# A change to a kernel

A Trainium2 kernel in raw Bass. Each change is traced through the code before it is run; then its result is given, and at the end why.

## The inputs

From the reference program:

~~~python
D_MODEL = 1024
BATCH = 1
SEQ = 1024
DEPTH = 1
CHUNK = 64
EPS = 1e-6
GDN_HEADS = 8
GDN_DK = 64
GDN_DV = 64
CONV_K = 4
GDN_QK = GDN_HEADS * GDN_DK
GDN_V = GDN_HEADS * GDN_DV
GDN_CONV_W = 2 * GDN_QK + GDN_V
FOX_HEADS = 8
FOX_DH = 64
FOX_W = FOX_HEADS * FOX_DH
Q_BLOCK = 128
N_BRANCH = 2
SPLIT_SIZES = (GDN_CONV_W, GDN_V, GDN_HEADS, GDN_HEADS,
               FOX_W, FOX_W, FOX_W, FOX_W, FOX_HEADS,
               N_BRANCH * D_MODEL)
D_IN = sum(SPLIT_SIZES)
kernel_name = "hybrid_gdn_fox_gated_merge"
_drawn_inputs = setup_inputs
def setup_inputs(seed: int = 0) -> dict:
    key = jax.random.key(seed)
    ks = jax.random.split(key, 20)
    f32 = jnp.float32
    nrm = lambda k, shape, scale: jax.random.normal(k, shape, f32) * scale
    gain = lambda k, shape: 1.0 + 0.02 * jax.random.normal(k, shape, f32)
    dt = jnp.exp(jax.random.uniform(ks[5], (DEPTH, GDN_HEADS), f32,
                                    math_log(0.001), math_log(0.1)))
    return {
        'x': jax.random.normal(ks[0], (BATCH, SEQ, D_MODEL), f32),
        'norm_w': gain(ks[1], (DEPTH, D_MODEL)),
        'w_in': nrm(ks[2], (DEPTH, D_MODEL, D_IN), D_MODEL ** -0.5),
        'gate_b': nrm(ks[3], (DEPTH, N_BRANCH * D_MODEL), 0.02),
        'conv_w': nrm(ks[4], (DEPTH, CONV_K, GDN_CONV_W), CONV_K ** -0.5),
        'a_log': jnp.log(jax.random.uniform(ks[6], (DEPTH, GDN_HEADS), f32, 1.0, 16.0)),
        'dt_bias': dt + jnp.log(-jnp.expm1(-dt)),
        'gdn_norm_w': gain(ks[7], (DEPTH, GDN_DV)),
        'f_bias': 2.0 + 0.1 * jax.random.normal(ks[8], (DEPTH, FOX_HEADS), f32),
        'fox_qn_w': gain(ks[9], (DEPTH, FOX_DH)),
        'fox_kn_w': gain(ks[10], (DEPTH, FOX_DH)),
        'fox_on_w': gain(ks[11], (DEPTH, FOX_DH)),
        'w_up_gdn': nrm(ks[12], (DEPTH, GDN_V, D_MODEL), GDN_V ** -0.5),
        'w_up_fox': nrm(ks[13], (DEPTH, FOX_W, D_MODEL), FOX_W ** -0.5),
        'w_out': nrm(ks[14], (DEPTH, D_MODEL, D_MODEL), D_MODEL ** -0.5),
        'final_norm_w': gain(ks[15], (D_MODEL,)),
    }
def setup_inputs(seed=0):
    import zlib
    import numpy as np
    out = dict(_drawn_inputs(seed))
    spreads = {}
    factors = {'norm_w': 3.235,
     'gate_b': 8.0,
     'gdn_norm_w': 8.0,
     'f_bias': 3.153,
     'fox_qn_w': 8.0,
     'fox_kn_w': 8.0,
     'fox_on_w': 8.0,
     'final_norm_w': 2.86}
    for name, (base, spread) in spreads.items():
        noise = np.random.default_rng([zlib.crc32(name.encode()), seed]).standard_normal(out[name].shape)
        drawn = base * np.exp(spread * noise) if base else spread * noise
        out[name] = __import__('jax').numpy.asarray(drawn.astype(out[name].dtype))
    for name, factor in factors.items():
        out[name] = (out[name] * factor).astype(out[name].dtype)
    return out
~~~

## The kernel

This version passes the check below. Parts that the changes do not touch are left out, as marked.

~~~python
import math
from contextlib import ExitStack
import concourse.bass as bass
from concourse import mybir
F32 = mybir.dt.float32
F32R = mybir.dt.float32r
I32 = mybir.dt.int32
ALU = mybir.AluOpType
ACT = mybir.ActivationFunctionType
ds = bass.ds
P = 128
HALF = 512
# ... lines 13 to 15 left out
DH = 64
C = 64
LN_SCALE = -0.5 * math.log(64.0)
def program(nc, x, norm_w, w_in, gate_b, conv_w, a_log, dt_bias, gdn_norm_w, f_bias,
            fox_qn_w, fox_kn_w, fox_on_w, w_up_gdn, w_up_fox, w_out, final_norm_w, out):
    _, S, D = x.shape
    H = a_log.shape[1]
    KT = D // P
    NT = S // P
# ... lines 25 to 54 left out
    with ctx:
        def sem(name):
            return ctx.enter_context(nc.semaphore(name))
        def sb(name, shape, dt=F32, where=ctx):
            return where.enter_context(nc.sbuf_tensor(name, shape, dt))
        pj = ctx.enter_context(nc.psum_tensor("pj", [P, 2, HALF], F32))
        pa = ctx.enter_context(nc.psum_tensor("pa", [P, 2, HALF], F32))
        pb = ctx.enter_context(nc.psum_tensor("pb", [P, 2, HALF], F32))
        pc = ctx.enter_context(nc.psum_tensor("pc", [P, 2, HALF], F32))
# ... lines 64 to 72 left out
        eps_t = vecs[:, 0:1]
# ... lines 74 to 100 left out
        def project(pe, n, slot, half, k, banks=2):
# ... lines 102 to 143 left out
        at = att[:, :].rearrange("p (x a i) -> p x a i", x=2 * NT, a=PAIRS)
# ... lines 145 to 215 left out
        ROWS = 2 * 32 + H
# ... lines 217 to 254 left out
        with nc.Block() as block:
# ... lines 256 to 408 left out
            def _(act):
# ... lines 410 to 413 left out
                def stats(t):
# ... lines 415 to 419 left out
                    nc.scalar.activation(stat[:, t:t + 1], stat[:, t:t + 1], ACT.Ln, bias=eps_t,
                                         scale=1.0 / D).then_inc(rstd_step, 1)
# ... lines 422 to 447 left out
                def take_rows(half):
                    act.wait_ge(pj_done, 2 * half + 1)
                    nc.scalar.activation(u_row[0:ROWS, HALF * half:HALF * half + HALF], (pj, pc)[half][0:ROWS, 0], ACT.Identity,
                                         bias=bias_s[0:ROWS], scale=sgn[0:ROWS]).then_inc(pj_free, 1)
# ... lines 452 to 527 left out
                for n in range(1, N_CONV + 1):
# ... lines 529 to 541 left out
                    if n == 8:
# ... lines 543 to 546 left out
                        nc.scalar.activation(glv[:, :], mq[:, 0, C - 1:C], ACT.Exp).then_inc(tokq_done, 1)
# ... lines 548 to 551 left out
                    if n == 12:
                        act.wait_ge(r_done, 5)
                        act.wait_ge(tok_mm, 1)
                        nc.scalar.activation(tokq[:, 0], rr[:, 2], ACT.Exp).then_inc(er_exp, 1)
                    silu_act(n)
                def tile_operands(t):
                    act.wait_ge(k_turned, t + 1)
                    for x in (2 * t, 2 * t + 1):
                        for p in range(PAIRS):
                            last = nc.scalar.activation(ktail[:, x, p], pa[:, p // 2, chunk_cols(2 * (x % 2) + p % 2)], ACT.Copy,
                                                        scale=tok3[:, 1, x, p:p + 1])
# ... lines 563 to 580 left out
                def z_exp(p):
# ... lines 582 to 586 left out
                    nc.scalar.activation(ebuf[:, :], zg[:, p], ACT.Exp, scale=-1.0).then_inc(zexp_done, 1)
                def z_sigmoid(p):
                    act.wait_ge(zg_step, 2 * p + 1)
                    nc.scalar.activation(ebuf[:, :], ebuf[:, :], ACT.Ln).then_inc(zexp_done, 1)
                    act.wait_ge(zexp_done, 3 * p + 2)
                    nc.scalar.activation(ebuf[:, :], ebuf[:, :], ACT.Exp, scale=-1.0).then_inc(zexp_done, 1)
                def o_norms(t):
                    o_t, sq_t, rs_t = (buf[:, :, tok_cols(t)] for buf in (qt, vt, kt))
                    act.wait_ge(ossq_mm, t + 1)
                    nc.scalar.activation(rs_t, o_banks(t)[:, 0].rearrange("p (a c) -> p a c", c=P), ACT.Ln, bias=eps_t,
                                         scale=1.0 / DH).then_inc(ors_done, 1)
                    act.wait_ge(ors_done, 2 * t + 1)
                    nc.scalar.activation(rs_t, rs_t, ACT.Exp, scale=-0.5).then_inc(ors_done, 1)
# ... lines 600 to 604 left out
                for t in range(NT):
# ... lines 606 to 616 left out
                    nc.scalar.activation(by_bank(qt[:, :, tok_cols(t)]), o_banks(t)[:, :, 0:2 * P].rearrange("p g (a c) -> p g a c", c=P),
                                         ACT.Copy).then_inc(o_out, 1)
                    act.wait_ge(o_out, 2 * t + 1)
                    nc.scalar.activation(vt[:, :, tok_cols(t)], qt[:, :, tok_cols(t)], ACT.Square).then_inc(o_out, 1)
# ... lines 621 to 626 left out
            def _(dve):
                nc.vector.memset(vecs[:, :], 0.0).then_inc(vec_step, 1)
                dve.wait_ge(vec_step, 1)
                nc.vector.memset(eps_t, EPS).then_inc(vec_step, 1)
# ... lines 631 to 641 left out
                def scaled(t):
# ... lines 643 to 645 left out
                    nc.vector.scalar_tensor_tensor(xs[:, t % 4], xt[:, t], stat[:, t:t + 1], nw_bc,
                                                   ALU.mult, ALU.mult).then_inc(xs_done, 1)
# ... lines 648 to 674 left out
                nc.vector.tensor_tensor(bias_s, bias_raw, sgn, ALU.mult).then_inc(vec_step, 1)
                dve.wait_ge(row_act, 1)
                nc.vector.tensor_scalar(coef, coef, -1.0, None, ALU.mult).then_inc(vec_step, 1)
                nc.vector.tensor_scalar(fox_nw["q"], fox_nw["q"], -(DH ** -0.5), None, ALU.mult).then_inc(vec_step, 1)
# ... lines 679 to 681 left out
                def row_sums():
                    dve.wait_ge(row_act, 4)
                    nc.vector.scalar_tensor_tensor(sp_row[0:ROWS], u_row[0:ROWS], 0.0, e_row[0:ROWS], ALU.max, ALU.add).then_inc(row_dve, 1)
                    dve.wait_ge(row_dve, 1)
                    nc.vector.tensor_scalar(sp_row[0:ROWS], sp_row[0:ROWS], coef[0:ROWS], None, ALU.mult).then_inc(row_dve, 1)
                    dve.wait_ge(row_dve, 2)
                    nc.vector.tensor_tensor_scan(crow[0:ROWS], keep_row[0:ROWS], sp_row[0:ROWS], 0.0, ALU.mult, ALU.add).then_inc(row_dve, 1)
                def conv(n):
                    dve.wait_ge(pj_free, 2 * n + 4)
                    y = qkv[:, TILE_M[n]]
                    for d in range(CONV):
# ... lines 693 to 695 left out
                        if d == 0:
                            nc.vector.tensor_scalar(y, src, tap, None, ALU.mult).then_inc(conv_step, 1)
                        else:
                            dve.wait_ge(conv_step, CONV * (n - 1) + d)
                            nc.vector.scalar_tensor_tensor(y, src, tap, y, ALU.mult, ALU.add).then_inc(conv_step, 1)
# ... lines 701 to 703 left out
                    nc.vector.tensor_scalar(ebuf[:, :], ebuf[:, :], LN_MAX, 1.0, ALU.min, ALU.add).then_inc(silu_step, 1)
# ... lines 705 to 712 left out
                    nc.vector.tensor_tensor(y, y, ebuf[:, :], ALU.mult).then_inc(silu_step, 1)
                done = [0]
                def substitute(count):
                    for _ in range(count):
# ... lines 717 to 720 left out
                        part = tmp[:, 0:j * w].rearrange("p (c i) -> p c i", i=w)
                        dve.wait_ge(m_step, 2 * j - 1)
                        nc.vector.tensor_tensor(part, tm[:, j:j + 1, j + 1:C].broadcast_to([P, j, w]),
                                                tm[:, 0:j, j:j + 1].broadcast_to([P, j, w]), ALU.mult).then_inc(m_step, 1)
                        dve.wait_ge(m_step, 2 * j)
                        nc.vector.tensor_tensor(tm[:, 0:j, j + 1:C], tm[:, 0:j, j + 1:C], part, ALU.add).then_inc(m_step, 1)
# ... lines 727 to 731 left out
                for n in range(1, N_CONV + 1):
                    conv(n)
                    if n == 7:
# ... lines 735 to 737 left out
                        nc.vector.scalar_tensor_tensor(rr[:, 0], mq[:, 2], -0.5, mq[:, 1], ALU.mult, ALU.add).then_inc(r_done, 1)
                        nc.vector.scalar_tensor_tensor(rr[:, 1], mq[:, 2], 0.5, mq[:, 0], ALU.mult, ALU.add).then_inc(r_done, 1)
                        dve.wait_ge(r_done, 1)
                        nc.vector.tensor_tensor(rr[:, 0], rr[:, 0], mq[:, 0], ALU.add).then_inc(r_done, 1)
                    if n == 8:
                        dve.wait_ge(tokq_done, 4)
                        nc.vector.tensor_scalar(glr[:, 0], glr[:, 0], glv[:, :], None, ALU.mult).then_inc(tokq_done, 1)
# ... lines 745 to 749 left out
                    if n == 11:
                        dve.wait_ge(mq_loaded, 64)
                        nc.vector.scalar_tensor_tensor(rr[:, 2], mq[:, 3], -0.5, mq[:, 0], ALU.mult, ALU.add).then_inc(r_done, 1)
                        dve.wait_ge(r_done, 4)
                        nc.vector.tensor_scalar(rr[:, 2], rr[:, 2], LN_SCALE, None, ALU.add).then_inc(r_done, 1)
                dve.wait_ge(dk_exp, 2)
                dve.wait_ge(kk_loaded, 16)
                nc.vector.scalar_tensor_tensor(tm, tm, -1.0, dk, ALU.mult, ALU.mult).then_inc(m_step, 1)
                def tile_scores(t):
# ... lines 759 to 761 left out
                    nc.vector.tensor_tensor(scores, pb[:, :, 0:PAIRS * C].rearrange("p g (x i) -> p g x i", x=2), scores,
                                            ALU.mult).then_inc(at_done, 1)
                def scale_q(t):
                    dve.wait_ge(er_loaded[t % 2], 32 * (t // 2) + 32)
                    dve.wait_ge(kq_mm, t + 1)
                    nc.vector.tensor_tensor(qt[:, :, tok_cols(t)], qt[:, :, tok_cols(t)], er_slot(t),
                                            ALU.mult).then_inc(qg_done, 1)
# ... lines 769 to 791 left out
                def chunk(t, c):
# ... lines 793 to 796 left out
                    nc.vector.tensor_tensor(s_dec, now, gl[:, x].unsqueeze(2).broadcast_to([P, PAIRS, DH]),
                                            ALU.mult).then_inc(s_decay, 1)
# ... lines 799 to 801 left out
                    nc.vector.tensor_tensor(from_keys, pb[:, 0, 0:PAIRS * DH].rearrange("p (a d) -> p a d", d=DH),
                                            tok3[:, 0, x].unsqueeze(2).broadcast_to([P, PAIRS, DH]),
                                            ALU.mult).then_inc(r_step, 1)
# ... lines 805 to 811 left out
                    nc.vector.tensor_tensor(by_bank(after), by_bank(s_dec),
                                            pb[:, :, S_COL:S_COL + 2 * DH].rearrange("p g (a d) -> p g a d", d=DH),
                                            ALU.add).then_inc(s_done, 1)
                def z_plus(p):
                    dve.wait_ge(zexp_done, 3 * p + 1)
                    nc.vector.tensor_scalar(ebuf[:, :], ebuf[:, :], LN_MAX, 1.0, ALU.min, ALU.add).then_inc(zg_step, 1)
                def z_gate(p):
                    dve.wait_ge(zexp_done, 3 * p + 3)
                    nc.vector.scalar_tensor_tensor(zg[:, p], zg[:, p], gdn_nw, ebuf[:, :], ALU.mult,
                                                   ALU.mult).then_inc(zg_step, 1)
                def o_scale(t):
                    o_t = qt[:, :, tok_cols(t)]
                    dve.wait_ge(ors_done, 2 * t + 2)
                    nc.vector.tensor_tensor(o_t, o_t, kt[:, :, tok_cols(t)], ALU.mult).then_inc(o_normed, 1)
# ... lines 826 to 858 left out
            def _(pe):
# ... lines 860 to 869 left out
                def project_half(n, half):
# ... lines 871 to 875 left out
                    if (n, half) == (0, 0):
                        part = slice(0, 2 * P)
                        for k in range(KT):
                            nc.tensor.matmul(o[:, part], w_hi[:, 0, k, used], h_hi[:, k, part], start=(k == 0), stop=False)
                            nc.tensor.matmul(o[:, part], w_hi[:, 0, k, used], h_lo[:, k, part], start=False, stop=False)
                            nc.tensor.matmul(o[:, part], w_lo[:, 0, k, used], h_hi[:, k, part], start=False, stop=(k == KT - 1))
                        pe.wait_ge(h_done, 2 * 4 + 2)
                        cols = slice(2 * P, 4 * P)
# ... lines 884 to 907 left out
                def head_sums(n, src):
# ... lines 909 to 912 left out
                    for half in range(2):
                        for p in range(PAIRS):
                            last = nc.tensor.matmul(pa[32 * p:32 * p + 32, half], sel[:, :],
                                                    src[:, p, HALF * half:HALF * half + HALF], start=True, stop=True)
# ... lines 917 to 1023 left out
                def from_values(t, c):
# ... lines 1025 to 1028 left out
                    for p in range(PAIRS):
                        for b in range(2):
# ... lines 1031 to 1034 left out
                            outs = nc.tensor.matmul(o_banks(t)[half_rows(1 - b), p // 2, chunk_cols(2 * (p % 2) + c)], vt[rows, p, cols],
                                                    at[rows, x, p], start=False, stop=True, skip_group_check=True)
# ... lines 1037 to 1064 left out
        with ExitStack() as late:
            ohl = sb("ohl", [P, KT, 2, D], F32R, where=late)
            fn_bc = sb("fn_bc", [P, D], where=late)
            fstat = sb("fstat", [P, 2, 3], where=late)
        st = ctx.enter_context(ExitStack())
        mst = sb("mst", [P, HALF], where=st)
        gate = sb("gate", [P, HALF], where=st)
# ... lines 1072 to 1076 left out
        usq = sb("usq", [P, HALF], where=st)
        fk = sb("fk", [P, S], where=st)[:, :]
        fac = sb("fac", [P, HALF], where=st)
        lift = sb("lift", [P, HALF], F32R, where=st)
# ... lines 1081 to 1091 left out
        gates = sb("gates", [P, 4, HALF], where=st)
# ... lines 1093 to 1096 left out
        weight = [[fa[:, 2 + n, HALF * b:HALF * b + HALF] for b in range(2)] for n in range(2)]
        total = [[fa[:, 4 + n, HALF * b:HALF * b + HALF] for b in range(2)] for n in range(2)]
        merged = fa
        rbc, rbc_k = rv[:, 0], rv[:, 1]
        gate_b1, mst_b1 = fa[:, 5, 0:HALF], fa[:, 6, 0:HALF]
# ... lines 1102 to 1111 left out
        xo = w_raw[:, :, :, :].rearrange("p a k n -> p a (k n)")
        m_hi, m_lo = h_hi, h_lo
        banks = (pj, pa, pb, pc)
# ... lines 1115 to 1165 left out
        up2_read = sem("up2_read")
        wo_loaded = [sem("wo_loaded0"), sem("wo_loaded1")]
        o_hi_done = sem("o_hi_done")
        o_ready = sem("o_ready")
        m_hi_done = sem("m_hi_done")
        m_ready = sem("m_ready")
        xo_loaded = [sem("xo_loaded0"), sem("xo_loaded1")]
# ... lines 1173 to 1178 stand in the diff
        EARLY = 2
        SLOTS = 12
        PER = SLOTS + 1
        UNITS = 2 * SLOTS
        STEPS = PER * PAIRS
        TAIL = 4
        AHEAD = 32
# ... lines 1186 to 1214 left out
        def half_cols(h):
            return slice(HALF * h, HALF * h + HALF)
        def head_rows(hh):
            return slice(DH * hh, DH * hh + DH)
# ... lines 1219 to 1224 left out
        def max_piece(i):
            if i < 4:
                return i, slice(0, P * i + P)
            b = 4 + (i - 4) // 2
            return b, slice(HALF * (i % 2), HALF if i % 2 == 0 else P * b + P)
        def span_of(v):
            h, j = slot(v)
            return slice(max(0, P * j - HALF * h), HALF)
# ... lines 1233 to 1242 left out
        with nc.Block() as block:
            @block.sync
            def _(sp):
# ... lines 1246 to 1258 left out
                def load_fox(dst, part, p, loaded):
                    row = (part * PAIRS + p) * P
# ... lines 1261 to 1266 left out
                def norm_rows(p):
                    sp.wait_ge(frow_act, 2 * p + 2)
                    for hh in range(2):
                        sp.dma_start(fr_dram[p, hh].rearrange("t (f s) -> (t f) s", f=2),
                                     rbc[hh:P:32, 0:HALF]).then_inc(frow_stored, 16)
# ... lines 1272 to 1282 left out
                def store_y(p, h):
                    sp.wait_ge(yb_done, 2 * p + h + 1)
                    sp.dma_start(y_dram[P * p:P * p + P, half_cols(h)], u_buf[:, half_cols(h)]).then_inc(y_stored[h], 16)
# ... lines 1286 to 1345 left out
                def load_x(t):
                    if t >= 2:
                        sp.wait_ge(final_done, 2 * (t - 2) + 2)
                    sp.dma_start(xo[:, t % 2], x[0, P * t:P * t + P, :]).then_inc(xo_loaded[t % 2], 16)
                load_wo(2)
                load_wo(3)
                sp.wait_ge(w_ready, N3 + GATE_TILES)
                load_x(0)
                load_x(1)
                sp.wait_ge(up2_read, 2 * KT)
                sp.dma_start(fn_bc[:, :], final_norm_w.partition_broadcast(P)).then_inc(fn_loaded, 16)
                for k in range(4, KT):
# ... lines 1358 to 1363 stand in the diff
                pool.wait_ge(const_made, 1)
                nc.gpsimd.affine_select(mst[:, 0:P], mst[:, 0:P], pattern=[[-1, P]], base=0, channel_multiplier=1,
                                        compare_op=ALU.is_ge, fill=-NEG).then_inc(const_made, 1)
                def load_c(p):
                    for hh in range(2):
                        if p:
                            pool.wait_ge(m_read[hh], reads_through(p - 1, SLOTS - 1))
# ... lines 1371 to 1374 left out
            def _(act):
                def squares(p, n, src, loaded):
# ... lines 1377 to 1383 left out
                    nc.scalar.activation(dst, src, ACT.Square).then_inc(fsq_done, 1)
                def row_norms(p):
                    act.wait_ge(fsum_mm, p + 1)
                    act.wait_ge(f_normed, 2 * p)
                    nc.scalar.activation(rbc[:, 0:HALF], side_bank, ACT.Ln, bias=eps_t, scale=1.0 / DH).then_inc(frow_act, 1)
                    act.wait_ge(frow_act, 2 * p + 1)
                    nc.scalar.activation(rbc[:, 0:HALF], rbc[:, 0:HALF], ACT.Exp, scale=-0.5).then_inc(frow_act, 1)
                def high_part(p, n):
# ... lines 1392 to 1396 left out
                    nc.scalar.activation(dst, src, ACT.Copy).then_inc(qk_hi, 1)
                def split_w_hi(tile):
# ... lines 1399 to 1401 left out
                    nc.scalar.activation(w_hi[:, slot], w_raw[:, 0], ACT.Copy).then_inc(w_hi_done, 1)
                def split_up_hi(tile):
# ... lines 1404 to 1409 left out
                    nc.scalar.activation(up_hi[:, tile % 2], up_source(tile), ACT.Copy).then_inc(up_hi_done, 1)
                def gate_exp(v, psum, dst):
                    act.wait_ge(pj_done, 2 * N3 + v + 1)
                    nc.scalar.activation(dst, psum, ACT.Exp, bias=ngb[:, v // 2:v // 2 + 1], scale=-1.0).then_inc(pj_free, 1)
                def sigmoid(v, buf):
                    act.wait_ge(gate_plus, v + 1)
                    nc.scalar.activation(buf, buf, ACT.Ln).then_inc(gate_act, 1)
                    act.wait_ge(gate_act, 2 * v + 1)
                    nc.scalar.activation(buf, buf, ACT.Exp, scale=-1.0).then_inc(gate_act, 1)
# ... lines 1419 to 1421 left out
                def store_m(v):
                    act.wait_ge(up_free, v + 1)
                    act.dma_start(m_dram[P * (v // 2):P * (v // 2) + P, half_cols(v % 2)],
                                  mst_b1 if v == 1 else mst[:, :]).then_inc(m_stored, 16)
                def weights(p, v):
# ... lines 1427 to 1435 left out
                    for hh in range(2):
# ... lines 1437 to 1439 left out
                        nc.scalar.activation(dst[:, cols], bank(u, hh)[:, cols], ACT.Exp, bias=ccol[:, col:col + 1],
                                             scale=-1.0).then_inc(p_exp[hh], 1)
                def take_out(p, h):
# ... lines 1443 to 1448 left out
                    nc.scalar.activation(u_buf[:, half_cols(h)], pv_bank, ACT.Copy).then_inc(usq_done, 1)
                    if n:
                        act.wait_ge(ss_mm, n)
                    nc.scalar.activation(usq[:, :], pv_bank, ACT.Square).then_inc(usq_done, 1)
                def sum_square(n):
# ... lines 1454 to 1456 left out
                    nc.scalar.activation(fac[:, :], side_bank, ACT.Square, scale=math.sqrt(EPS)).then_inc(den_sq, 1)
                def out_norm(n):
                    act.wait_ge(ss_mm, n + 1)
                    nc.scalar.activation(fac[:, :], side_bank, ACT.Ln, scale=1.0 / DH).then_inc(t_act, 1)
                    act.wait_ge(t_act, 2 * n + 1)
                    nc.scalar.activation(fac[:, :], fac[:, :], ACT.Exp, scale=-0.5).then_inc(t_act, 1)
                def values_out(p, h):
# ... lines 1464 to 1466 left out
                    nc.scalar.activation(v_tok[:, 4 * h:4 * h + 4], side_bank.rearrange("p (t d) -> p t d", d=P),
                                         ACT.Copy).then_inc(v_out, 1)
                def ya_high(k):
                    nc.scalar.activation(ya_hi[:, k], zg[:, k], ACT.Copy).then_inc(ya_hi_done, 1)
# ... lines 1471 to 1484 left out
                for hh in range(2):
                    nc.scalar.activation(identr[head_rows(hh), :], ident[head_rows(hh), head_rows(hh)], ACT.Copy)
                    nc.scalar.activation(mask_swap[head_rows(hh), :], mst[head_rows(1 - hh), 0:P], ACT.Copy)
                nc.scalar.activation(maskr[:, :], mst[:, 0:P], ACT.Copy).then_inc(const_made, 2)
                nc.scalar.activation(onesr[:, :], ones[:, :], ACT.Copy).then_inc(const_made, 1)
                act.wait_ge(c_turned, 1)
                nc.scalar.activation(ccol[:, 0:H * NT], side_bank[:, 0:H * NT], ACT.Copy, scale=-1.0).then_inc(const_made, 1)
# ... lines 1492 to 1497 left out
                for g in range(STEPS + TAIL):
                    p, s = divmod(g, PER)
                    v = s - 1
                    if g < STEPS and s:
# ... lines 1502 to 1507 left out
                        if v == 3:
                            act.wait_ge(z_act, 3 * p + 2)
                            nc.scalar.activation(fv, fv, ACT.Exp, scale=-1.0).then_inc(z_act, 1)
# ... lines 1511 to 1524 left out
                    if g < STEPS:
                        if v == 2 and p:
                            out_norm(2 * p - 1)
                        if v == 1:
                            act.wait_ge(fz_loaded, 16 * p + 16)
                            act.wait_ge(v_turned, 2 * p + 2)
                            nc.scalar.activation(fv, fz, ACT.Exp, scale=-1.0).then_inc(z_act, 1)
                        if v == 2:
                            act.wait_ge(z_step, 2 * p + 1)
                            nc.scalar.activation(fv, fv, ACT.Ln).then_inc(z_act, 1)
# ... lines 1535 to 1552 left out
                def out_high(k):
                    act.wait_ge(wo_loaded[k % 2], 16 * (k // 2 + 1))
                    nc.scalar.activation(ohl[:, k, 0], wo_raw[:, k % 2], ACT.Copy).then_inc(o_hi_done, 1)
# ... lines 1556 to 1559 left out
                for i in range(KT + 1):
# ... lines 1561 to 1563 left out
                    if i == 0:
                        act.wait_ge(up_done, 2 * KT)
                        for k in range(PAIRS):
# ... lines 1567 to 1570 left out
                            nc.scalar.activation(yb_hi[:, k], yb_raw[k], ACT.Copy).then_inc(yb_hi_done, 1)
# ... lines 1572 to 1585 left out
                        out_high(i - 2)
                act.wait_ge(pj_done, 2 * N3 + 4 * KT)
                for k in range(KT):
                    act.wait_ge(up2_read, 2 * k + 2)
                    nc.scalar.activation(m_hi[:, k], merged[:, k], ACT.Copy).then_inc(m_hi_done, 1)
                    if k == EARLY:
                        act.wait_ge(up_done, 4 * KT)
# ... lines 1593 to 1599 stand in the diff
                        if t:
                            act.wait_ge(fsq2_done, 5 * t)
                        else:
                            act.wait_ge(m_ready, KT)
                            act.wait_ge(o_ready, KT)
                        nc.scalar.activation(merged[:, 0, half_cols(half)], xo[:, s, half_cols(half)], ACT.Square,
                                             accum_out=fstat[:, s, half:half + 1]).then_inc(fsq2_done, 1)
                        if half == 0:
                            act.wait_ge(fsq2_done, 5 * t + 1)
                            nc.scalar.activation(fstat[:, s, 2:3], fstat[:, s, 0:1], ACT.Identity, bias=eps_t,
                                                 scale=1.0 / D).then_inc(fsq2_done, 1)
                    act.wait_ge(fsq2_done, 5 * t + 3)
                    nc.scalar.activation(fstat[:, s, 1:2], fstat[:, s, 1:2], ACT.Ln, bias=fstat[:, s, 2:3],
                                         scale=1.0 / D).then_inc(fsq2_done, 1)
                    act.wait_ge(fsq2_done, 5 * t + 4)
                    nc.scalar.activation(fstat[:, s, 1:2], fstat[:, s, 1:2], ACT.Exp, scale=-0.5).then_inc(fsq2_done, 1)
                    for half in range(2):
# ... lines 1617 to 1622 stand in the diff
            def _(dve):
                nc.vector.tensor_scalar(ngb[:, :], cst[:, 64:64 + 2 * KT], -1.0, None, ALU.mult).then_inc(ngb_done, 1)
                nc.vector.memset(ones[:, :], 1.0).then_inc(ngb_done, 1)
                nc.vector.memset(mcol[:, :], 0.0).then_inc(ngb_done, 1)
                nc.vector.scalar_tensor_tensor(pick[:, :], ident[:, 0:4], -1.0, ident[:, DH:DH + 4], ALU.mult,
                                               ALU.subtract).then_inc(ngb_done, 1)
                def normalise(p, n):
# ... lines 1630 to 1633 left out
                    nc.vector.scalar_tensor_tensor(t, fv if p == 0 and n else t, fox_nw[name], rows, ALU.mult,
                                                   ALU.mult).then_inc(f_normed, 1)
# ... lines 1636 to 1651 left out
                def plus(v, buf):
                    dve.wait_ge(pj_free, 2 * N3 + v + 3)
                    nc.vector.tensor_scalar(buf, buf, LN_MAX, 1.0, ALU.min, ALU.add).then_inc(gate_plus, 1)
                def gated(v, buf, dst):
# ... lines 1656 to 1661 left out
                    nc.vector.tensor_tensor(dst, pv_bank if v == 1 else pj[:, 1], buf, ALU.mult).then_inc(up_free, 1)
                def row_max(p, i):
# ... lines 1664 to 1667 left out
                    for hh in range(2):
# ... lines 1669 to 1683 left out
                        if last:
                            edge = psum[:, cols.stop - cols.start - P:]
                            nc.vector.tensor_tensor(edge, edge, maskr[:, :].bitcast(F32), ALU.add).then_inc(m_read[hh], 1)
                            dve.wait_ge(m_read[hh], reads_through(p, i) - 1)
                        nc.vector.tensor_tensor_reduce(psum, c_all[:, hh, cols], psum, 1.0, start, ALU.add, ALU.min,
                                                       end).then_inc(m_read[hh], 1)
                def spread_max(p, h):
# ... lines 1691 to 1697 left out
                    nc.vector.tensor_tensor(lift[:, :].rearrange("p (b c) -> p b c", c=P),
                                            side_bank[:, 0:P].unsqueeze(1).broadcast_to([P, 4, P]),
                                            pick[:, :].unsqueeze(2).broadcast_to([P, 4, P]), ALU.mult).then_inc(r_made, 1)
                def add_weights(p, v):
# ... lines 1702 to 1705 left out
                    for hh in range(2):
# ... lines 1707 to 1709 left out
                        nc.vector.tensor_tensor(total[h][hh][:, cols], total[h][hh][:, cols], weight[v % 2][hh][:, cols],
                                                ALU.add).then_inc(acc_done, 1)
                def add_squares(n):
                    dve.wait_ge(den_sq, n + 1)
                    dve.wait_ge(usq_done, 2 * n + 2)
                    nc.vector.tensor_tensor(usq[:, :], usq[:, :], fac[:, :], ALU.add).then_inc(u_step, 1)
                def out_gate(p, h):
                    dve.wait_ge(usq_done, 2 * (2 * p + h) + 1)
                    dve.wait_ge(z_step, 2 * p + 2)
                    cols = half_cols(h)
                    nc.vector.tensor_tensor(u_buf[:, cols], u_buf[:, cols], fz[:, cols], ALU.mult).then_inc(u_step, 1)
                def out_y(p, h):
                    n = 2 * p + h
                    cols = half_cols(h)
                    dve.wait_ge(u_step, 2 * n + 2 - h)
                    dve.wait_ge(t_act, 2 * n + 2)
                    nc.vector.tensor_tensor(u_buf[:, cols], u_buf[:, cols], fac[:, :], ALU.mult).then_inc(yb_done, 1)
# ... lines 1727 to 1751 left out
                for g in range(STEPS + TAIL):
# ... lines 1753 to 1779 left out
                    elif v < 4:
# ... lines 1781 to 1789 left out
                        if v == 2:
                            dve.wait_ge(z_act, 3 * p + 1)
                            nc.vector.tensor_scalar(fv, fv, LN_MAX, 1.0, ALU.min, ALU.add).then_inc(z_step, 1)
# ... lines 1793 to 1799 left out
                        if v == 3:
                            spread_max(p, 1)
                            dve.wait_ge(z_act, 3 * p + 3)
                            nc.vector.scalar_tensor_tensor(fz, fz, fox_nw["o"], fv, ALU.mult, ALU.mult).then_inc(z_step, 1)
# ... lines 1804 to 1826 left out
                def merged_low(k):
                    dve.wait_ge(m_hi_done, k + 1)
                    nc.vector.tensor_tensor(m_lo[:, k], merged[:, k], m_hi[:, k].bitcast(F32),
                                            ALU.subtract).then_inc(m_ready, 1)
                def merge(v):
# ... lines 1832 to 1834 left out
                    nc.vector.tensor_tensor(gates[:, v % 4], up_banks[v % 6], gates[:, v % 4], ALU.mult).then_inc(up_free, 1)
                    dve.wait_ge(up_free, 2 * KT + v + 1)
                    dve.wait_ge(ma_loaded[i % 2], (SIDE if i % 2 == 0 else 0) + 16 * (i // 2) + 16)
                    nc.vector.tensor_tensor(merged[:, i, half_cols(h)], ma[:, i % 2, half_cols(h)], gates[:, v % 4],
                                            ALU.add).then_inc(up2_read, 1)
# ... lines 1840 to 1854 left out
                        for h in range(2):
                            merge(2 * i - 2 + h)
                    if i and KT + i + 1 < GATE_TILES:
                        split_up_lo(KT + i + 1)
                    if i in (2, 3):
                        out_low(i - 2)
                for k in range(2, KT):
# ... lines 1862 to 1868 stand in the diff
                    for half in range(2):
                        dve.wait_ge(out_mm, 2 * t + half + 1)
                        nc.vector.tensor_tensor(xo[:, s, half_cols(half)], xo[:, s, half_cols(half)], banks[t % 4][:, half],
                                                ALU.add).then_inc(sum_done, 1)
                    if t >= 2:
                        dve.wait_ge(out_stored[s], 32 * (t // 2))
                    else:
                        dve.wait_ge(m_ready, KT)
                    for half in range(2):
                        dve.wait_ge(sum_done, 4 * t + half + 1)
                        nc.vector.tensor_tensor(y[:, half_cols(half)], xo[:, s, half_cols(half)], fn_bc[:, half_cols(half)],
                                                ALU.mult).then_inc(sum_done, 1)
                    dve.wait_ge(fsq2_done, 5 * t + 5)
                    for half in range(2):
# ... lines 1883 to 1888 stand in the diff
                def gate_product(v, k):
                    tile, half = divmod(v, 2)
                    n = N3 + tile
                    if k == 0:
                        if half == 0:
                            pe.wait_ge(w_ready, n + 1)
                        if v == 1:
# ... lines 1896 to 1905 left out
                    cols = half_cols(half)
# ... lines 1907 to 1911 left out
                def up_product(v, k, o, y_hi, y_lo):
# ... lines 1913 to 1915 left out
                    cols = half_cols(half)
# ... lines 1917 to 1936 left out
                def head_sums(p):
# ... lines 1938 to 1941 left out
                    for n in range(4):
                        last = nc.tensor.matmul(side_bank[32 * n:32 * n + 32], sel[:, :], src[n // 2][:, half_cols(n % 2)],
# ... lines 1944 to 1981 left out
                def key_scores(p, v):
# ... lines 1983 to 1985 left out
                    keys = slice(P * j, P * j + P)
                    queries = slice(HALF * h + cols.start, HALF * h + HALF)
                    unit_free(UNITS * p + u)
                    for m, (q_part, k_part) in enumerate(((q_hi, k_hi), (q_lo, k_hi), (q_hi, k_lo))):
# ... lines 1990 to 2000 left out
                def past_only(p, v):
                    off = span_of(v).start
                    for part in range(2):
                        for hh in range(2):
                            turn = (maskr, mask_swap)[part ^ hh]
                            last = nc.tensor.matmul(bank(sum_unit(v), hh)[:, off + DH * part:off + DH * part + DH],
                                                    turn[head_rows(hh), :], identr[head_rows(hh), :], start=False,
                                                    stop=(part == 1))
                            if part:
# ... lines 2010 to 2071 left out
                for v, bank_of in enumerate((pj[:, 1], pv_bank)):
# ... lines 2073 to 2135 left out
                            pe.wait_ge(up_free, 2 * KT + v - 5)
                        for k in range(PAIRS):
                            up_product(2 * KT + v, k, up_banks[v % 6], yb_hi, yb_lo)
                for i in range(1, KT + 1):
                    if i < KT:
                        for h in range(2):
# ... lines 2142 to 2150 stand in the diff
                    if k == KT - 1:
                        last.then_inc(out_mm, 1)
                BANK_ORDER = (0, 3, 1, 2)
                for k in range(KT):
                    pe.wait_ge(m_ready, k + 1)
                    pe.wait_ge(o_ready, k + 1)
                    for t in BANK_ORDER if k < KT - 1 else range(4):
                        if k == 0:
                            if t == 0:
                                pe.wait_ge(pj_free, 2 + 2 * N3 + 4 * KT)
                            else:
                                pe.wait_ge(up_free, 2 * KT + (14, 16, 12)[t - 1])
                        for half in range(2):
                            part(t, half, k)
# ... lines 2165 to 2172 stand in the diff
def kernel(**inputs):
    import numpy as _np
    import concourse.bacc as _bacc
    from concourse import mybir as _mybir
    from concourse.bass_utils import run_bass_kernel_spmd as _run
    nc = _bacc.Bacc("TRN2", target_bir_lowering=False, num_devices=1)
# ... lines 2179 to 2188 left out
~~~

## The check

Each version is built for the chip and then run in the instruction-level simulator with its race detector on. The run must end, and the outputs must be finite and agree with the reference within bounds. A version can fail by a data race, a semaphore race, a deadlock, NaN or inf, wrong values, a read of memory that it has not written, or a refusal by the build. The simulator fills memory that was never written with NaN and refuses most reads of bytes that still belong to an earlier tile.

## Change 1, to the kernel above

~~~diff
--- before.py
+++ after.py
@@ -1173,6 +1173,8 @@
         fn_loaded = sem("fn_loaded")
         out_mm = sem("out_mm")
         sum_done = sem("sum_done")
+        LAST_SUMS = (1, 2, 5)
+        LAST_PIECES = (slice(0, HALF), slice(HALF, HALF + 2 * P), slice(HALF + 2 * P, 2 * HALF))
         fsq2_done = sem("fsq2_done")
         final_done = sem("final_done")
         out_stored = [sem("out_stored0"), sem("out_stored1")]
@@ -1358,6 +1360,9 @@
                     load_wo(k)
                 for t in range(2, NT):
                     load_x(t)
+                t, s = NT - 1, (NT - 1) % 2
+                sp.wait_ge(final_done, 2 * t + 1)
+                sp.dma_start(out[0, P * t:P * t + P, half_cols(0)], merged[:, 2 + s, half_cols(0)]).then_inc(out_stored[s], 16)
             @block.gpsimd
             def _(pool):
                 nc.gpsimd.memset(mst[:, 0:P], 0.0).then_inc(const_made, 1)
@@ -1593,7 +1598,7 @@
                         act.wait_ge(up2_read, 2 * KT)
                     if k >= EARLY:
                         out_high(k)
-                for t in range(NT):
+                for t in range(NT - 1):
                     s = t % 2
                     for half in range(2):
                         act.wait_ge(sum_done, 4 * t + half + 1)
@@ -1617,6 +1622,28 @@
                         act.wait_ge(final_done, 2 * t + half + 1)
                         act.dma_start(out[0, P * t:P * t + P, half_cols(half)],
                                       merged[:, 2 + s, half_cols(half)]).then_inc(out_stored[s], 16)
+                t, s = NT - 1, (NT - 1) % 2
+                for n, cols in enumerate(LAST_PIECES):
+                    act.wait_ge(sum_done, 4 * t + LAST_SUMS[n])
+                    act.wait_ge(fsq2_done, 5 * t + 2 * n)
+                    at = (0, 1, 0)[n]
+                    nc.scalar.activation(merged[:, 0, cols], xo[:, s, cols], ACT.Square,
+                                         accum_out=fstat[:, s, at:at + 1]).then_inc(fsq2_done, 1)
+                    if n < 2:
+                        act.wait_ge(fsq2_done, 5 * t + 2 * n + 1)
+                        nc.scalar.activation(fstat[:, s, 2:3], fstat[:, s, at:at + 1], ACT.Identity,
+                                             bias=fstat[:, s, 2:3] if n else eps_t, scale=1.0 / D).then_inc(fsq2_done, 1)
+                act.wait_ge(fsq2_done, 5 * t + 5)
+                nc.scalar.activation(fstat[:, s, 1:2], fstat[:, s, 0:1], ACT.Ln, bias=fstat[:, s, 2:3],
+                                     scale=1.0 / D).then_inc(fsq2_done, 1)
+                act.wait_ge(fsq2_done, 5 * t + 6)
+                nc.scalar.activation(fstat[:, s, 1:2], fstat[:, s, 1:2], ACT.Exp, scale=-0.5).then_inc(fsq2_done, 1)
+                act.wait_ge(fsq2_done, 5 * t + 7)
+                act.wait_ge(sum_done, 4 * t + 6)
+                nc.scalar.activation(merged[:, 2 + s, half_cols(1)], merged[:, 2 + s, half_cols(1)], ACT.Copy,
+                                     scale=fstat[:, s, 1:2]).then_inc(fsq2_done, 1)
+                act.wait_ge(fsq2_done, 5 * t + 8)
+                act.dma_start(out[0, P * t:P * t + P, half_cols(1)], merged[:, 2 + s, half_cols(1)]).then_inc(out_stored[s], 16)
                 for s in range(2):
                     act.wait_ge(out_stored[s], 32 * (NT // 2))
             @block.vector
@@ -1862,7 +1889,7 @@
                     merged_low(k)
                     out_low(k)
                 dve.wait_ge(fn_loaded, 16)
-                for t in range(NT):
+                for t in range(NT - 1):
                     s = t % 2
                     y = merged[:, 2 + s]
                     dve.wait_ge(xo_loaded[s], 16 * (t // 2 + 1))
@@ -1883,6 +1910,30 @@
                         dve.wait_ge(sum_done, 4 * t + half + 3)
                         nc.vector.tensor_scalar(y[:, half_cols(half)], y[:, half_cols(half)], fstat[:, s, 1:2], None,
                                                 ALU.mult).then_inc(final_done, 1)
+                t, s = NT - 1, (NT - 1) % 2
+                y = merged[:, 2 + s]
+                def last_sum(n):
+                    cols = LAST_PIECES[n]
+                    dve.wait_ge(out_mm, 2 * t + n + 1)
+                    nc.vector.tensor_tensor(xo[:, s, cols], xo[:, s, cols],
+                                            banks[t % 4][:, :, :].rearrange("p h c -> p (h c)")[:, cols],
+                                            ALU.add).then_inc(sum_done, 1)
+                def last_weight(n):
+                    cols = LAST_PIECES[n]
+                    dve.wait_ge(sum_done, 4 * t + LAST_SUMS[n])
+                    nc.vector.tensor_tensor(y[:, cols], xo[:, s, cols], fn_bc[:, cols], ALU.mult).then_inc(sum_done, 1)
+                dve.wait_ge(xo_loaded[s], 16 * (t // 2 + 1))
+                last_sum(0)
+                last_sum(1)
+                dve.wait_ge(out_stored[s], 32 * (t // 2))
+                last_weight(0)
+                last_weight(1)
+                last_sum(2)
+                last_weight(2)
+                dve.wait_ge(sum_done, 4 * t + 3)
+                dve.wait_ge(fsq2_done, 5 * t + 7)
+                nc.vector.tensor_scalar(y[:, half_cols(0)], y[:, half_cols(0)], fstat[:, s, 1:2], None,
+                                        ALU.mult).then_inc(final_done, 1)
             @block.tensor
             def _(pe):
                 done = [0]
@@ -2142,9 +2193,12 @@
                             for k in range(KT):
                                 gate_product(2 * KT + 2 * i + h, k)
                     up_b(i - 1)
-                def part(t, half, k):
+                def part(t, half, k, piece=None):
                     o = banks[t % 4][:, half]
                     rows, cols = slice(P * t, P * t + P), half_cols(half)
+                    if piece is not None:
+                        cols = LAST_PIECES[1 + piece]
+                        o = o[:, 2 * P * piece:2 * P * piece + 2 * P]
                     nc.tensor.matmul(o, m_hi[:, k, rows], ohl[:, k, 0, cols], start=(k == 0), stop=False)
                     nc.tensor.matmul(o, m_hi[:, k, rows], ohl[:, k, 1, cols], start=False, stop=False)
                     last = nc.tensor.matmul(o, m_lo[:, k, rows], ohl[:, k, 0, cols], start=False, stop=(k == KT - 1))
@@ -2165,8 +2219,13 @@
                 for t in range(4, NT):
                     for half in range(2):
                         pe.wait_ge(sum_done, 4 * (t - 4) + half + 1)
-                        for k in range(KT):
-                            part(t, half, k)
+                        if (t, half) == (NT - 1, 1):
+                            for piece in range(2):
+                                for k in range(KT):
+                                    part(t, half, k, piece)
+                        else:
+                            for k in range(KT):
+                                part(t, half, k)
         st.close()
 _INS = ['x', 'norm_w', 'w_in', 'gate_b', 'conv_w', 'a_log', 'dt_bias', 'gdn_norm_w', 'f_bias', 'fox_qn_w', 'fox_kn_w',
         'fox_on_w', 'w_up_gdn', 'w_up_fox', 'w_out', 'final_norm_w']
~~~

### Trace

1. Hunks in order.
- Names: `LAST_SUMS = (1, 2, 5)`; `LAST_PIECES` = columns 0:512, 512:768, 768:1024.
- SP: after the `load_x` calls, waits `final_done` and stores half 0 of tile 7 from `merged[:, 3]`, incrementing `out_stored[1]`.
- ACT: loop shortened to t = 0..6; tile 7 written out with three squares, two Identity steps, Ln, Exp, a Copy with scale, and one store.
- DVE: loop shortened to 0..6; tile 7 has three sums, three weightings and one final scaling.
- PE: `part` gains `piece`; tile 7 half 1 becomes two column groups, both in `banks[3][:, 1]`, that is `pc[:, 1]`.

2. Constants. D = 1024, P = 128, so KT = 8 and NT = 8. For the last tile t = 7, s = 1, 4t = 28, 5t = 35.

3. Does `sum_done` reach the named values? Each earlier tile adds 4 (two sums, two weightings), giving 28 after tile 6. Tile 7 on DVE: `last_sum(0)` 29, `last_sum(1)` 30, `last_weight(0)` 31, `last_weight(1)` 32, `last_sum(2)` 33, `last_weight(2)` 34. `4 * t + LAST_SUMS[n]` gives 29, 30, 33, exactly the three sums. ACT's Copy waits `4 * t + 6` = 34, which covers both weightings of half 1. All increments come from DVE, a strict FIFO. The counts agree.

4. `out_mm`. `part` increments once per call with `k == KT - 1`. Tiles 0..6 give 14, tile 7 half 0 gives 15, piece 0 gives 16, piece 1 gives 17. `last_sum(n)` waits `2 * t + n + 1` = 15, 16, 17. No hang here.

5. `fsq2_done`. Earlier tiles give 5 each, so 35; the last printed wait of tile 6 is for 34, with its Exp making 35. Tile 7: n = 0 waits 35, Square 36, waits 36, Identity 37. n = 1 waits 37, Square 38, waits 38, Identity 39. n = 2 waits 39, Square 40. Ln waits 40 and makes 41; Exp waits 41 and makes 42; Copy waits 42 and makes 43; the store waits 43. DVE's scaling waits 42, the Exp. Every wait is reachable and names the needed producer.

6. Is the statistic right? `fstat[:, 1, 2]` becomes s0/D + eps, then s1/D plus that through the `bias` operand. The third square overwrites `fstat[:, 1, 0]` after the wait for 39, so the first Identity has read it. Ln reads s2/D + bias. The sum equals the whole row's mean square plus eps. Input and output of the second Identity are the same single column, elementwise, and its bias is the old value. For the Copy, scale is a per-partition pointer in SBUF, the form that `ktail` already takes. Values are sound.

7. Could tile 7's `fstat` writes strike tile 5's reader? DVE's tile 5 scaling reads `fstat[:, 1, 1:2]` and increments `final_done`; ACT waits `2 * t + half + 1` for t = 5 (12) before its stores, long before tile 7. Ordered.

8. `final_done` and the SP store. Tiles 0..6 give 14, the one new scaling gives 15. SP waits `2 * t + 1` = 15, so the DVE write is complete. `load_x(7)` waits 12, earlier in SP's program. ACT no longer waits for half 1's scaling from DVE, since ACT does it itself and waits 43 before its DMA. DVE writes columns 0:512 and ACT writes 512:1024, disjoint.

9. `out_stored[1]`. Tiles 1, 3, 5 give 96; DVE waits `32 * (t // 2)` = 96 before weighting into `merged[:, 3]`. Could the new SP increment meet that wait? It needs `final_done` 15, which follows this wait in DVE's program. The ACT store needs `sum_done` 34, also after it. The final wait is 128 = 96 + 16 + 16, needing all of them. No semaphore race.

10. `merged[:, 0, cols]` is scratch for squares. Tile 6's squares are complete by the wait for 35, and tile 7's three ranges are disjoint. `xo[:, 1]` is read by both ACT and DVE after the sums, and reads do not conflict. The local name `at` in ACT's function appears in no other printed line of that function.

11. PE groups. Piece 0 writes `pc[:, 1, 0:256]` with weights columns 512:768; piece 1 writes `pc[:, 1, 256:512]` with 768:1024. DVE's flattened view maps 512:768 and 768:1024 to the same places. Piece 1's `start=(k == 0)` clears the written bits of the whole bank. Does that spoil piece 0? The Trainium skill's PSUM page says only bits are cleared, not data, and piece 0 adds nothing afterwards. Values survive. The reuse wait, `sum_done` 4·3 + 2 = 14, frees tile 3's half 1 bank.

12. Is the bank itself kept to one engine? Before the change each `out_mm` increment closed a whole bank: tile 7 half 1 finished its 24 matmuls before DVE read `pc[:, 1]`. Now the last matmul of piece 0 raises `out_mm` to 16, and PE goes straight on: inside `for piece in range(2): for k in range(KT): part(t, half, k, piece)` there is no wait between the pieces. So 24 matmuls to `pc[:, 1, 256:512]` follow at once.

13. Meanwhile DVE runs `dve.wait_ge(out_mm, 2 * t + n + 1)` with n = 1, value 16, then the `tensor_tensor` that reads `pc[:, 1, 0:256]` on all 128 partitions. Its end raises `sum_done` to 30, for which PE never waits. Its start does not require 17. Nothing orders the read with piece 1's writes, in either direction.

14. Do disjoint columns save it? `HALF` = 512 fp32 is 2 KiB, so `pc[:, 1]` is exactly one bank, and both accesses cover all four quadrants. The Trainium skill's PSUM page states that a TensorE write and a VectorE read in one bank and quadrant collide even at different addresses, raising `PSUM_COLLISION`, with wrong data for the reader. `last_sum(0)` is different: it reads `pc[:, 0]` while PE writes `pc[:, 1]`, separate banks.

15. Could DVE always be late enough? It would have to arrive after all 24 matmuls of piece 1. DVE only has `last_sum(0)` before it, whose input (15) was ready a whole piece earlier, apart from any backlog from tile 6. The purpose of the split is that this sum runs during piece 1, and no line prevents it.

16. Weighing. Semaphore values, the statistic, stores and slot reuse all close. The open place is `pc[:, 1]`, read by DVE for columns 512:768 while PE fills its other half. Byte ranges do not overlap, so finite wrong values or a hang are not expected in simulation; the remaining doubt is whether the race detector works by bank or by bytes. The forecast is a PSUM bank conflict between PE's piece 1 and `last_sum(1)`.

Verdict before the run: it fails with a data race (chance of passing: 23 in 100).

### Result

The version failed with a data race.

~~~text
PsumBankConflict: PSUM bank conflict (core 0): DVE READ(pc) and the earlier PE WRITE(pc) both use PSUM bank 7, partitions 0-31, and nothing orders them: the earlier instruction is PE instruction #5198 and engine DVE is only synchronized with PE instructions through #5179.
Prior Instruction I-10625 :  PE Matmult out=[dt.float32@pc_set+768:[[1024, 128], [1, 256]]] in=[dt.float32r@ohl_set+13056:[[16384, 128], [1, 256]], dt.float32r@h_hi_set+7040:[[8192, 128], [1, 128]]] start_tensor_calc=False stop_tensor_calc=False tile_size=(128, 128) tile_position=(0, 0) 
Current Instruction I-7737 : DVE TensorTensor wait:S[out_mm]>=16 out=[dt.float32@w_raw_set+1536:[[2048, 128], [1, 256]]] in=[dt.float32@w_raw_set+1536:[[2048, 128], [1, 256]], dt.float32@pc_set+512:[[1024, 128], [1, 256]]] op=AluOpType.add  update:S[sum_done]++1
~~~

## Trying a fix

Steps 12 to 14 found it: `DVE READ(pc)` of `pc_set+512`, waiting `out_mm` 16, is `last_sum(1)`; PE #5198, writing `pc_set+768`, is piece 1, beyond #5179. Piece 1 needs another bank; tile 4's `pj[:, 1]` keeps the overlap once `sum_done` reaches 18.

~~~diff
--- before.py
+++ after.py
@@ -1917,5 +1917,5 @@
                     dve.wait_ge(out_mm, 2 * t + n + 1)
                     nc.vector.tensor_tensor(xo[:, s, cols], xo[:, s, cols],
-                                            banks[t % 4][:, :, :].rearrange("p h c -> p (h c)")[:, cols],
+                                            banks[(t + n // 2) % 4][:, :, :].rearrange("p h c -> p (h c)")[:, cols],
                                             ALU.add).then_inc(sum_done, 1)
                 def last_weight(n):
@@ -2199,5 +2199,5 @@
                     if piece is not None:
                         cols = LAST_PIECES[1 + piece]
-                        o = o[:, 2 * P * piece:2 * P * piece + 2 * P]
+                        o = banks[(t + piece) % 4][:, half, 2 * P * piece:2 * P * piece + 2 * P]
                     nc.tensor.matmul(o, m_hi[:, k, rows], ohl[:, k, 0, cols], start=(k == 0), stop=False)
                     nc.tensor.matmul(o, m_hi[:, k, rows], ohl[:, k, 1, cols], start=False, stop=False)
@@ -2222,4 +2222,5 @@
                         if (t, half) == (NT - 1, 1):
                             for piece in range(2):
+                                pe.wait_ge(sum_done, 4 * (t - 4 + piece) + half + 1)
                                 for k in range(KT):
                                     part(t, half, k, piece)
~~~

Piece 1 writes `pj[:, 1, 256:512]`, and `last_sum(2)` reads the same range; `last_sum(1)` keeps `pc[:, 1]` to itself. The wait for 4·4 + 2 = 18 covers tile 4's read of `pj[:, 1]`, and DVE reaches it without tile 7, so no cycle arises. `out_mm` still ends at 17. The remaining risk is a second fault in the new stores or `fstat` chain, though their counts close. Chance of passing: 93 in 100.

The patched version passed the check.

The run confirms that the split works with piece 1 in `pj[:, 1]`; the patched version was not run on a chip. The patch cures the fault and keeps the overlap of `last_sum(1)` with piece 1. Its wait adds order against tile 4's sum, the bank's last reader. For piece 0 it repeats the wait for 14 that stands just above, which is redundant and adds no order. Nothing of the change is given up.

## Why change 1 failed

The Trainium skill's PSUM page gives the rule: two engines may not use one bank and quadrant at the same time, even at different columns. Before the change, one `out_mm` increment closed the whole of tile 7's half 1, so DVE read the bank only after its last matmul.

A chip can be harmed: the skill page reports `PSUM_COLLISION`, status 1004 and wrong data for the reader when the accesses coincide.

The trace in hindsight. The forecast was right, by the real cause. Steps 12 to 14 decided it. One side statement is false. Step 6 says that input and output of the second Identity are the same single column; with n = 1 its input is `fstat[:, s, at:at + 1]`, column 1, and its output is column 2, which it shares with its bias. It changes nothing, since the sum in column 2 is still s0/D + eps + s1/D. The counts recompute as written: `sum_done` 29 to 34, `out_mm` 15 to 17, `fsq2_done` 36 to 43, `final_done` 15, `out_stored[1]` 96 and 128. The patched version leaves these counts as they are and passes. The result settles step 16's doubt: between two engines in PSUM the checker compares banks and quadrants, not bytes.

To carry over. When a matmul output is split so that an engine can evacuate the first piece early, check that the next piece goes to a different PSUM bank or to other partition quadrants, or that a wait keeps its writes apart from the read. Where it takes a new bank, check also that the bank's last reader is waited for. Disjoint columns in the same bank and quadrants do not suffice.
